# A change to a kernel

A Trainium2 kernel in Tile. Each change is traced through the code before it is run; then its result is given, and at the end why.

## The inputs

From the reference program:

~~~python
D_MODEL = 2048
BATCH = 1
SEQ = 256
DEPTH = 2
CHUNK = 64
Q_BLOCK = 128
D_MIX = D_MODEL
D_POOL = D_MIX // 2
D_DIFF = D_MIX - D_POOL
POOL_WINDOWS = (2, 4, 8, 16)
N_POOL_GROUPS = len(POOL_WINDOWS)
POOL_GROUP_DIM = D_POOL // N_POOL_GROUPS
DIFF_HEADS = 8
DIFF_V_DIM = D_DIFF // DIFF_HEADS
DIFF_QK_DIM = DIFF_V_DIM // 2
D_QK = DIFF_HEADS * 2 * DIFF_QK_DIM
D_IN = 2 * D_POOL + 2 * D_QK + 2 * D_DIFF
ROPE_THETA = 10000.0
EPS = 1e-6
NEG_INF = -1e30
kernel_name = "hybrid_pool_diffattn_sandwich_adaln"
_drawn_inputs = setup_inputs
def setup_inputs(seed: int = 0) -> dict:
    key = jax.random.key(seed)
    ks = jax.random.split(key, 20)
    f32 = jnp.float32
    nrm = lambda k, shape, s: jax.random.normal(k, shape, f32) * s
    x = jax.random.normal(ks[0], (BATCH, SEQ, D_MODEL), f32)
    c = jax.random.normal(ks[1], (BATCH, D_MODEL), f32)
    offset = jax.random.randint(ks[2], (BATCH, 1), 0, 8192, dtype=jnp.int32)
    positions = offset + jnp.arange(SEQ, dtype=jnp.int32)[None, :]
    return {
        "x": x,
        "c": c,
        "positions": positions,
        "w_ada": nrm(ks[3], (DEPTH, D_MODEL, 3 * D_MODEL), 0.1 * D_MODEL ** -0.5),
        "b_ada": nrm(ks[4], (DEPTH, 3 * D_MODEL), 0.01),
        "g_pre": 1.0 + nrm(ks[5], (DEPTH, D_MODEL), 0.02),
        "w_in": nrm(ks[6], (DEPTH, D_MODEL, D_IN), D_MODEL ** -0.5),
        "w_pool": nrm(ks[7], (DEPTH, N_POOL_GROUPS, POOL_GROUP_DIM, POOL_GROUP_DIM), POOL_GROUP_DIM ** -0.5),
        "pool_scale": 1.0 + nrm(ks[8], (DEPTH, D_POOL), 0.02),
        "lambda_q1": nrm(ks[9], (DEPTH, DIFF_QK_DIM), 0.1),
        "lambda_k1": nrm(ks[10], (DEPTH, DIFF_QK_DIM), 0.1),
        "lambda_q2": nrm(ks[11], (DEPTH, DIFF_QK_DIM), 0.1),
        "lambda_k2": nrm(ks[12], (DEPTH, DIFF_QK_DIM), 0.1),
        "subln_g": 1.0 + nrm(ks[13], (DEPTH, DIFF_V_DIM), 0.02),
        "w_out": nrm(ks[14], (DEPTH, D_MIX, D_MODEL), D_MIX ** -0.5),
        "g_post": 1.0 + nrm(ks[15], (DEPTH, D_MODEL), 0.02),
    }
def setup_inputs(seed=0):
    import zlib
    import numpy as np
    out = dict(_drawn_inputs(seed))
    spreads = {}
    factors = {'pool_scale': 3.661, 'lambda_q1': 3.883, 'subln_g': 3.893, 'g_post': 2.684}
    for name, (base, spread) in spreads.items():
        noise = np.random.default_rng([zlib.crc32(name.encode()), seed]).standard_normal(out[name].shape)
        drawn = base * np.exp(spread * noise) if base else spread * noise
        out[name] = __import__('jax').numpy.asarray(drawn.astype(out[name].dtype))
    for name, factor in factors.items():
        out[name] = (out[name] * factor).astype(out[name].dtype)
    return out
~~~

## The kernel

This version passes the check below.

~~~python
import math
from contextlib import ExitStack
import numpy as np
import concourse.bass as bass
import concourse.tile as tile
from concourse import mybir
from concourse._compat import with_exitstack
F32 = mybir.dt.float32
F32R = mybir.dt.float32r
BF16 = mybir.dt.bfloat16
I32 = mybir.dt.int32
AF = mybir.ActivationFunctionType
ALU = mybir.AluOpType
AX = mybir.AxisListType
PSUM = bass.MemoryType.PSUM
DEPTH = 2
S = 256
D = 2048
P = 128
NST = S // P
KT = D // P
NB = 512
H = 8
DQK = 64
HALF = 32
CHUNK = 64
WINDOWS = (2, 4, 8, 16)
EPS = 1e-6
NEG = -1e30
SCALE = 1.0 / math.sqrt(DQK)
LAM_INIT = [0.8 - 0.6 * math.exp(-0.3 * i) for i in range(DEPTH)]
INV_FREQ = (
    1.0, 0.7498942, 0.56234133, 0.4216965, 0.31622776, 0.23713736, 0.17782794, 0.13335215,
    0.1, 0.07498942, 0.056234129, 0.042169649, 0.031622775, 0.023713738, 0.017782794, 0.013335215,
    0.01, 0.0074989423, 0.0056234132, 0.0042169648, 0.0031622779, 0.0023713738, 0.0017782794, 0.0013335215,
    0.001, 0.00074989418, 0.00056234130, 0.00042169649, 0.00031622778, 0.00023713738, 0.00017782794, 0.00013335215,
)
U, GP, Q, K, V, GD = (0, 1), (2, 3), (4, 5), (6, 7), (8, 9), (10, 11)
def _pi_parts():
    hi, lo = 2 * math.pi, 2.4492935982947064e-16
    parts, rem = [], hi
    for _ in range(5):
        q = 2.0 ** (math.floor(math.log2(rem)) - 7)
        p = math.floor(rem / q) * q
        parts.append(p)
        rem -= p
    last = parts[:2] + [(hi - parts[0] - parts[1]) + lo]
    return parts, last
class Unit:
    def __init__(self, w, l, nb, k, first, last, more):
        self.w, self.l, self.nb, self.k = w, l, nb, k
        self.first, self.last, self.more = first, last, more
        self.extras = []
class Kern:
    def __init__(self, ctx, tc, a, out):
        self.tc, self.nc, self.a, self.out = tc, tc.nc, a, out
        pool = lambda name, bufs, **kw: ctx.enter_context(tc.tile_pool(name=name, bufs=bufs, **kw))
        self.cp = pool("cp", 1)
        self.sp = pool("sp", 2)
        self.zp = pool("zp", 12)
        self.hp = pool("hp", 9)
        self.rawp = pool("rawp", 4)
        self.wp = pool("wp", 3)
        self.adap = pool("adap", 3)
        self.tp = pool("tp", 4)
        self.pp = pool("pp", 2)
        self.accp = pool("accp", 4, space=PSUM)
        self.psp = pool("psp", 4, space=PSUM)
        self.dp = pool("dp", 2, space=bass.MemoryType.DRAM)
        self.n = 0
        self.live = 0
    def name(self, s):
        self.n += 1
        return f"{s}{self.n}"
    def t(self, pool, shape, tag, dt=F32, **kw):
        return pool.tile(shape, dt, tag=tag, name=self.name(tag), **kw)
    def ps(self):
        self.live += 1
        return self.t(self.psp, [P, 512], "ps")
    def setup(self):
        nc, a, cp = self.nc, self.a, self.cp
        c_row = [self.t(self.adap, [1, D // 2], "ada") for _ in range(2)]
        for i in range(2):
            nc.sync.dma_start(c_row[i], a["c"][:, i * D // 2 : (i + 1) * D // 2])
        self.pos_i = self.t(cp, [P, NST], "posi", I32)
        nc.sync.dma_start(self.pos_i, a["positions"])
        self.invf = self.t(cp, [P, HALF], "invf")
        nc.sync.dma_start(self.invf, a["invf"])
        self.cols = self.t(cp, [P, DEPTH, 80], "cols")
        nc.sync.dma_start(self.cols, a["cols"])
        self.ident = self.t(cp, [P, P], "ident")
        nc.sync.dma_start(self.ident, a["ident"])
        self.ones = self.t(cp, [1, P], "ones")
        nc.vector.memset(self.ones, 1.0)
        self.halfpi = self.t(cp, [P, 1], "halfpi")
        nc.vector.memset(self.halfpi, math.pi / 2)
        self.ind = self.t(cp, [1, P], "ind", BF16)
        nc.vector.memset(self.ind, 0.0)
        nc.vector.memset(self.ind[:, 0:CHUNK], 1.0)
        self.neg = self.t(cp, [1, CHUNK], "neg", BF16)
        nc.vector.memset(self.neg, NEG)
        self.sqj = self.t(cp, [P, NB], "sqj", BF16)
        self.load_x()
        self.cb = self.t(cp, [P, D], "cb")
        for j in range(4):
            b = self.ps()
            nc.tensor.matmul(b, self.ones, c_row[j // 2][0:1, (j % 2) * 512 : (j % 2 + 1) * 512], start=True, stop=True)
            nc.scalar.copy(self.cb[:, j * 512 : (j + 1) * 512], b)
            if j == 2:
                self.squares(0)
        self.live -= 4
        self.rope_angles()
        self.b1 = self.t(cp, [P, DEPTH, 32], "b1")
        nc.vector.tensor_scalar(self.b1, self.cols[:, :, 16:48], 1.0, None, op0=ALU.add)
        self.mod = [self.t(cp, [P, 2, 48], f"mod{l}") for l in range(DEPTH)]
        self.A = [self.t(cp, [P, KT], f"A{l}") for l in range(DEPTH)]
        self.B = [self.t(cp, [P, KT], f"B{l}") for l in range(DEPTH)]
    def load_x(self):
        self.x = [self.t(self.cp, [P, D], f"x{st}") for st in range(NST)]
        for st in range(NST):
            self.nc.sync.dma_start(self.x[st], self.a["x"][st * P : (st + 1) * P, :])
    def late_setup(self):
        nc, a, cp = self.nc, self.a, self.cp
        self.band = self.t(cp, [P, 4, 272], "band")
        nc.sync.dma_start(self.band, a["band"])
        lam = self.t(self.tp, [P, DEPTH, 4, DQK], "t2")
        nc.sync.dma_start(lam.rearrange("p l v d -> p (l v d)"), a["lam"].partition_broadcast(P))
        for _ in range(self.LAG):
            yield 0
        self.nlam = self.t(cp, [P, DEPTH], "nlam")
        prod = self.t(self.tp, [P, 2 * DEPTH, DQK], "t2")
        for l in range(DEPTH):
            for j in range(2):
                nc.vector.tensor_tensor(prod[:, 2 * l + j, :], lam[:, l, 2 * j, :], lam[:, l, 2 * j + 1, :], op=ALU.mult)
        dots = self.t(self.sp, [P, 2 * DEPTH], "lamdots")
        nc.vector.tensor_reduce(dots, prod, axis=AX.X, op=ALU.add)
        ex = self.t(self.sp, [P, DEPTH, 2], "lamexp")
        nc.scalar.activation(ex.rearrange("p l j -> p (l j)"), dots, AF.Exp)
        for l in range(DEPTH):
            nc.vector.scalar_tensor_tensor(
                self.nlam[:, l : l + 1], ex[:, l, 1:2], LAM_INIT[l], ex[:, l, 0:1], op0=ALU.subtract, op1=ALU.subtract
            )
    def rope_angles(self):
        nc, cp = self.nc, self.cp
        v = nc.vector
        W = NST * HALF
        ft, it = self.t(self.tp, [P, 5, W], "t2"), self.t(self.tp, [P, 2, W], "t2", I32)
        pos = self.t(cp, [P, NST], "posf")
        v.tensor_copy(pos, self.pos_i)
        ang, nf, nh, nl, mag = (ft[:, i, :] for i in range(5))
        ni, hi_i = it[:, 0, :], it[:, 1, :]
        for st in range(NST):
            v.tensor_scalar(ang[:, st * HALF : (st + 1) * HALF], self.invf, pos[:, st : st + 1], None, op0=ALU.mult)
        parts, last = _pi_parts()
        inv = 1.0 / (2 * math.pi)
        sh = 8192.0
        v.tensor_scalar(ni, ang, inv, None, op0=ALU.mult)
        v.tensor_copy(nf, ni)
        v.tensor_scalar(hi_i, nf, 1.0 / sh, None, op0=ALU.mult)
        v.tensor_copy(nh, hi_i)
        v.scalar_tensor_tensor(nl, nh, -sh, nf, op0=ALU.mult, op1=ALU.add)
        terms = [(41000.0 * sh * p, nh, sh * p) for p in parts] + [(sh / 2 * p, nl, p) for p in parts]
        terms.sort(key=lambda z: -z[0])
        for _, n, c in terms:
            v.scalar_tensor_tensor(ang, n, -c, ang, op0=ALU.mult, op1=ALU.add)
        v.tensor_scalar(ni, ang, inv, None, op0=ALU.mult)
        v.tensor_copy(nf, ni)
        for c in last:
            v.scalar_tensor_tensor(ang, nf, -c, ang, op0=ALU.mult, op1=ALU.add)
        v.scalar_tensor_tensor(mag, ang, -1.0, ang, op0=ALU.mult, op1=ALU.max)
        self.mag, self.ang = mag, ang
    def rope_sines(self):
        nc, cp = self.nc, self.cp
        mag, ang = self.mag, self.ang
        self.cos = [self.t(cp, [P, NST, HALF], f"cos{i}") for i in range(2)]
        self.sin = [self.t(cp, [P, NST, 2, HALF], f"sin{i}") for i in range(2)]
        cos, sin = self.cos[1], self.sin[1]
        nc.scalar.activation(cos.rearrange("p s d -> p (s d)"), mag, AF.Sin, bias=self.halfpi, scale=-1.0)
        a3 = ang.rearrange("p (s d) -> p s d", s=NST)
        nc.scalar.activation(sin[:, :, 1, :], a3, AF.Sin)
    def rope_tables(self):
        v, cos, sin = self.nc.vector, self.cos[1], self.sin[1]
        v.tensor_scalar(sin[:, :, 0, :], sin[:, :, 1, :], -1.0, None, op0=ALU.mult)
        v.tensor_scalar(self.cos[0], cos, SCALE, None, op0=ALU.mult)
        v.tensor_scalar(self.sin[0], sin, SCALE, None, op0=ALU.mult)
    def rsqrt(self, ss, n, mul, tag, eng):
        x = self.t(self.sp, [P, n], tag + "x")
        yi = self.t(self.sp, [P, n], tag + "y", I32)
        self.rsqrt_start(x, yi, ss, mul, eng)
        y = yi.bitcast(F32)
        h = self.t(self.sp, [P, n], tag + "h")
        for _ in range(3):
            if eng is self.nc.vector:
                eng.scalar_tensor_tensor(h, y, -0.5, y, op0=ALU.mult, op1=ALU.mult)
                eng.tensor_tensor(h, h, x, op=ALU.mult)
                eng.scalar_tensor_tensor(y, h, 1.5, y, op0=ALU.add, op1=ALU.mult)
            else:
                eng.tensor_tensor(h, y, y, op=ALU.mult)
                eng.tensor_tensor(h, h, x, op=ALU.mult)
                eng.tensor_scalar(h, h, -0.5, 1.5, op0=ALU.mult, op1=ALU.add)
                eng.tensor_tensor(y, y, h, op=ALU.mult)
        return y
    def rsqrt_start(self, x, yi, ss, mul, eng):
        v = self.nc.vector
        eng.tensor_scalar(x, ss, mul, EPS, op0=ALU.mult, op1=ALU.add)
        v.tensor_scalar(yi, x.bitcast(I32), 1, None, op0=ALU.logical_shift_right)
        v.tensor_scalar(yi, yi, -1, 0x5F3759DF, op0=ALU.mult, op1=ALU.add)
    def split(self, src, shape, hi_tag, lo_tag, pool):
        parts = [self.t(pool, shape, tag, F32R) for tag in (hi_tag, lo_tag)]
        self.split_into(*parts, src)
        return parts
    def split_into(self, hi, lo, src):
        self.nc.scalar.copy(hi, src)
        self.nc.vector.tensor_tensor(lo, src, hi.bitcast(F32), op=ALU.subtract)
    def ada_load(self, lead=False):
        if self.to_load:
            l, nt, i = self.to_load.pop(0)
            w = self.t(self.zp, [P, D // 2], "z") if lead else self.t(self.adap, [P, D // 2], "ada")
            self.nc.sync.dma_start(w, self.a["w_ada"][l, nt][:, i * D // 2 : (i + 1) * D // 2])
            self.loaded.append(w)
    def ada(self, l, nt, i, load=True):
        w = self.loaded.pop(0)
        self.nc.vector.scalar_tensor_tensor(
            w, w, 1.0, self.cb[:, i * D // 2 : (i + 1) * D // 2], op0=ALU.mult, op1=ALU.mult,
            accum_out=self.mod[l][:, i, nt : nt + 1],
        )
        if load:
            self.ada_load()
        if i and 16 <= nt < 32:
            self.ab(l, nt - 16)
            self.made[l] = nt - 15
            kp = (nt - 16) // 2
            if nt % 2 and l == self.l and kp not in self.begun:
                self.side.insert(0, self.begin_h(l, kp))
        if i and nt == 47:
            self.side.insert(0, self.gate(l))
    def ab(self, l, kt):
        v = self.nc.vector
        sl, m = slice(kt, kt + 1), self.mod[l]
        sc = slice(16 + kt, 17 + kt)
        v.scalar_tensor_tensor(self.A[l][:, sl], m[:, 0, sc], m[:, 1, sc], self.b1[:, l, sl], op0=ALU.add, op1=ALU.add)
        v.tensor_tensor(self.A[l][:, sl], self.A[l][:, sl], self.cols[:, l, 48 + kt : 49 + kt], op=ALU.mult)
        v.scalar_tensor_tensor(self.B[l][:, sl], m[:, 0, sl], m[:, 1, sl], self.cols[:, l, sl], op0=ALU.add, op1=ALU.add)
    def gate(self, l):
        nc = self.nc
        col = self.t(self.sp, [P, KT], "gcol")
        nc.vector.tensor_tensor(col, self.mod[l][:, 0, 32:48], self.mod[l][:, 1, 32:48], op=ALU.add)
        nc.vector.tensor_tensor(col, col, self.b1[:, l, 16:32], op=ALU.add)
        nc.vector.tensor_tensor(col, col, self.cols[:, l, 64:80], op=ALU.mult)
        yield 1
        b = self.ps()
        nc.tensor.transpose(b[0:KT, 0:P], col, self.ident)
        yield 0
        row = self.t(self.sp, [KT, P], "grow", bufs=1)
        nc.scalar.copy(row, b[0:KT, 0:P])
        self.live -= 1
        far = self.t(self.dp, [1, D], "gate")
        nc.sync.dma_start(far.rearrange("o (k p) -> (o k) p", p=P), row)
        while len(self.cat) < 4 or not self.pooled >= 4:
            yield 0
        self.G = self.t(self.cp, [P, D], "Gw")
        nc.sync.dma_start(self.G, far.partition_broadcast(P))
        self.G_made = True
    def squares(self, st):
        if st == 0:
            self.xss = self.t(self.sp, [P, NST, 4], "xss")
        for j in range(4):
            self.nc.scalar.activation(
                self.sqj, self.x[st][:, j * 512 : (j + 1) * 512], AF.Square, accum_out=self.xss[:, st, j : j + 1]
            )
    def pre_norm(self, eng):
        s1 = self.t(self.sp, [P, NST], "xs1")
        self.nc.vector.tensor_reduce(s1, self.xss, axis=AX.X, op=ALU.add)
        self.xr = self.rsqrt(s1, NST, 1.0 / D, "xr", eng)
        self.begun = set()
    def begin_h(self, l, kp, lead=False):
        self.begun.add(kp)
        return self.make_h(l, kp, lead)
    def make_h(self, l, kp, lead=False):
        nc = self.nc
        eng = nc.vector if lead else nc.gpsimd
        xn = self.t(self.tp, [P, NST, S], "t2")
        for st in range(NST):
            eng.tensor_scalar(xn[:, st, :], self.x[st][:, kp * S : (kp + 1) * S], self.xr[:, st : st + 1], None, op0=ALU.mult)
        yield 1
        b = self.ps()
        for i in range(2):
            for st in range(NST):
                nc.tensor.transpose(b[:, i * S + st * P : i * S + (st + 1) * P], xn[:, st, i * P : (i + 1) * P], self.ident)
        yield 0
        hf = self.t(self.tp, [P, 2, S], "hf", bufs=2)
        parts = [self.t(self.hp, [P, 2, S], tag, F32R) for tag in ("hhi", "hlo")]
        for i in range(2):
            kt = 2 * kp + i
            while kt >= self.made[l]:
                yield 0
            nc.scalar.activation(
                hf[:, i, :], b[:, i * S : (i + 1) * S], AF.Identity,
                bias=self.B[l][:, kt : kt + 1], scale=self.A[l][:, kt : kt + 1],
            )
            if lead:
                self.split_into(*(p[:, i, :] for p in parts), hf[:, i, :])
        self.live -= 1
        if not lead:
            self.split_into(*parts, hf)
        self.h[kp] = parts
    def load(self, u):
        u.raw = self.t(self.rawp, [P, 2, NB], "raw")
        self.nc.sync.dma_start(u.raw, self.a[u.w][u.l, u.nb][:, u.k : u.k + 2, :])
    def mm(self, u, acc, sts=range(NST)):
        nc = self.nc
        hi, lo = u.parts
        kw = {"skip_group_check": True} if u.more else {}
        lh, ll = (self.h if u.w == "w_in" else self.cat)[u.k // 2]
        for i in range(2):
            order = [(st, p) for st in sts for p in ((lh, hi), (lh, lo), (ll, hi))]
            if u is self.units[0]:
                order = [(st, p) for p in ((lh, hi), (ll, hi), (lh, lo)) for st in sts]
            f = u.first and i == 0 and not u.more
            e = u.last and i == 1
            seen = {st: 0 for st in sts}
            for st, (a, b) in order:
                seen[st] += 1
                nc.tensor.matmul(
                    acc[st], a[:, i, st * P : (st + 1) * P], b[:, i, :], start=f and seen[st] == 1, stop=e and seen[st] == 3, **kw
                )
    def accs(self):
        return [self.t(self.accp, [P, NB], "acc") for _ in range(NST)]
    DEEP, RAW, ADA = 2, 4, 3
    BANKS = 4
    TURN = 1
    LATE, LAG = 40, 6
    START = [1, 2]
    RATE = {(0, 0): 0.92, (0, 1): 0.8, (1, 0): 0.8, (1, 1): 1.0}
    ORDER = [Q[0], GD[0], K[0], GD[1], Q[1], GP[0], K[1], GP[1], V[0], U[0], U[1], V[1]]
    def plan(self):
        extras = []
        for l in range(DEPTH):
            for kt in range(KT):
                extras += [(l, nt, i) for nt in (kt, 16 + kt) for i in range(2)]
            extras += [(l, 32 + nt, i) for nt in range(KT) for i in range(2)]
        self.to_load = list(extras)
        units = []
        lead = []
        credit = 0.0
        kp_at = [[None] * 8 for _ in range(DEPTH)]
        def take(to):
            e = extras.pop(0)
            to.append(e)
            if e[2] and 16 <= e[1] < 32 and e[1] % 2:
                kp_at[e[0]][(e[1] - 16) // 2] = len(units) + 3
        while kp_at[0][self.START[0] - 1] is None:
            take(lead)
        for i in range(8):
            if kp_at[0][i]:
                kp_at[0][i] = 0
        for l in range(DEPTH):
            done, ended, visits = [0] * 12, [], []
            if l:
                kp_at[l] = [None if t is None else 0 for t in kp_at[l]]
            while len(ended) < 12:
                for b in range(12):
                    if done[b] == 8:
                        continue
                    av = sum(1 for t in kp_at[l] if t is not None and t <= len(units))
                    if av <= done[b]:
                        while kp_at[l][done[b]] is None:
                            take(units[-1].extras)
                        av = done[b] + 1
                    for kp in range(done[b], av):
                        u = Unit("w_in", l, b, 2 * kp, kp == done[b], kp == av - 1, done[b] > 0)
                        u.end = av == 8
                        units.append(u)
                        credit += self.RATE[l, 0]
                        while credit >= 1 and extras:
                            take(u.extras)
                            credit -= 1
                    done[b] = av
                    if av == 8:
                        ended.append(b)
            block = dict(zip(ended, self.ORDER))
            for u in units:
                if u.w == "w_in" and u.l == l:
                    u.nb = block[u.nb]
            out = [(nb, 0, 4) for nb in range(4)] + [(nb, 4, 8) for nb in (2, 3, 0, 1)]
            for nb, k0, k1 in out:
                if nb == 2 and k0:
                    while extras and extras[0][0] == l:
                        take(units[-2].extras)
                for kp in range(k0, k1):
                    last = kp == k1 - 1 and (k1 == 8 or nb < 2)
                    u = Unit("w_out", l, nb, 2 * kp, kp == 0 or kp == k0 and nb < 2, last, nb < 2 and k0 > 0)
                    u.end = kp == 7
                    units.append(u)
                    credit += self.RATE[l, 1]
                    while credit >= 1 and extras:
                        take(u.extras)
                        credit -= 1
            while l + 1 < DEPTH and kp_at[l + 1][self.START[l + 1] - 1] is None:
                take(units[-9].extras)
        return lead, units
    def run(self):
        lead, self.units = self.plan()
        self.loaded, self.side = [], []
        self.made, self.begun = [0] * DEPTH, set()
        self.l = 0
        self.h, self.cat = {}, {}
        self.at, self.needs, self.pairs, self.turning, self.pools = 0, {}, 0, False, False
        self.setup()
        for i in range(len(lead)):
            if i == len(lead) - 1:
                self.load(self.units[0])
            self.ada_load(True)
        for i in range(1, self.RAW):
            self.load(self.units[i])
            if i <= self.ADA:
                self.ada_load()
        for i, e in enumerate(lead):
            if i == 1:
                self.squares(1)
                self.pre_norm(self.nc.gpsimd)
                self.rope_sines()
            if i == 3:
                for kp in range(self.START[0]):
                    self.side.append(self.begin_h(0, kp, True))
            self.ada(*e, load=False)
            self.advance()
            if i == 4:
                self.rope_tables()
            if i == len(lead) - 2:
                self.nc.scalar.copy(*self.begin_split(0))
        self.end_split(0)
        while self.side:
            self.advance()
        for i in range(1, self.DEEP):
            self.split_unit(i)
        for l in range(DEPTH):
            self.layer(l)
    def split_unit(self, i):
        if i < len(self.units):
            self.nc.scalar.copy(*self.begin_split(i))
            self.end_split(i)
    def begin_split(self, i):
        u = self.units[i]
        u.parts = [self.t(self.wp, [P, 2, NB], tag, F32R) for tag in ("whi", "wlo")]
        return u.parts[0], u.raw
    def end_split(self, i):
        u = self.units[i]
        self.nc.vector.tensor_tensor(u.parts[1], u.raw, u.parts[0].bitcast(F32), op=ALU.subtract)
        if i + self.RAW < len(self.units):
            self.load(self.units[i + self.RAW])
    def advance(self):
        for g in list(self.side):
            if g not in self.needs:
                self.step(g)
            while g in self.needs and self.live + abs(self.needs[g]) <= self.BANKS:
                self.step(g)
                if self.needs.get(g, 0) >= 0:
                    break
    def step(self, g):
        try:
            self.needs[g] = next(g)
        except StopIteration:
            self.needs.pop(g, None)
            self.side.remove(g)
    def drain(self, cond):
        while not cond():
            self.advance()
    def slot(self):
        i = self.at
        u = self.units[i]
        self.split_unit(i + self.DEEP)
        if self.after:
            self.after.pop(0)()
        key = (u.w, u.nb)
        if u.first and key not in self.acc:
            self.preload(i)
        nxt = self.units[i + 1] if i + 1 < len(self.units) else None
        if nxt and u.last and nxt.first and nxt.w == u.w and nxt.l == u.l and nxt.more:
            self.preload(i + 1)
        self.mm(u, self.acc[key])
        self.at += 1
    def beside(self, u):
        self.advance()
        for e in u.extras:
            self.ada(*e)
    def preload(self, i):
        u = self.units[i]
        self.acc[u.w, u.nb] = acc = self.accs()
        if u.more:
            z = self.z if u.w == "w_in" else self.y
            for st in range(NST):
                self.nc.scalar.copy(acc[st], z[u.nb][:, st, :])
    def layer(self, l):
        self.l = l
        if l:
            self.squares(0)
            self.squares(1)
            self.pre_norm(self.nc.vector)
            self.h = {}
            for kp in range(self.made[l] // 2):
                self.side.append(self.begin_h(l, kp, kp < 2))
            self.drain(lambda: 0 in self.h)
        self.load_small(l)
        self.done, self.turned, self.pooled = set(), set(), 0
        self.z, self.y, self.acc, self.after = {}, {}, {}, []
        self.cat = {}
        self.G_made = False
        n = 0
        while self.units[self.at].w == "w_in":
            u = self.units[self.at]
            self.drain(lambda: u.k // 2 in self.h)
            self.slot()
            if u.last:
                self.after.append(lambda u=u: self.end_visit(u))
            self.beside(u)
            n += 1
            if n == self.LATE and l == 0:
                self.side.append(self.late_setup())
            if n == self.LATE + 8:
                self.side.append(self.load_pool_weights(l))
        while self.after:
            self.after.pop(0)()
        self.tail(l)
    def end_visit(self, u):
        nc, nb = self.nc, u.nb
        acc = self.acc.pop(("w_in", nb))
        if u.k // 2 == 0 or nb not in self.z:
            self.z[nb] = self.t(self.zp, [P, NST, NB], "z")
        z = self.z[nb]
        if u.end and nb in Q + K:
            self.rope(nb, acc)
        else:
            for st in range(NST):
                nc.scalar.activation(z[:, st, :], acc[st], AF.Silu if nb in GP + GD and u.end else AF.Copy)
        if u.end:
            self.done.add(nb)
            self.finished(u.l, nb)
    def load_small(self, l):
        nc = self.nc
        self.wps = self.t(self.cp, [P, 8, S], "Gw")
        self.subln = self.t(self.cp, [P, P], "subln")
    def load_pool_weights(self, l):
        nc = self.nc
        nc.sync.dma_start(self.subln, self.a["subln_g"][l : l + 1, :].partition_broadcast(P))
        nc.sync.dma_start(self.wps, self.a["w_pool"][l])
        wp = self.wps.rearrange("p (g c) d -> p g c d", g=4)
        pss = []
        for g in (0, 2):
            pss.append(self.t(self.tp, [P, 2, S], "t2"))
            nc.sync.dma_start(
                pss[-1].rearrange("p g d -> p (g d)"), self.a["pool_scale"][l : l + 1, g * S : (g + 2) * S].partition_broadcast(P)
            )
        for _ in range(self.LAG):
            yield 0
        nc.gpsimd.tensor_scalar(self.subln, self.subln, 1.0 - LAM_INIT[l], None, op0=ALU.mult)
        for g in (0, 2):
            for ct in range(2):
                w = wp[:, g : g + 2, ct, :]
                nc.gpsimd.tensor_tensor(w, w, pss[g // 2], op=ALU.mult)
            yield 0
    def finished(self, l, nb):
        if nb in GD:
            z = self.z[nb]
            for st in range(NST):
                zz = z[:, st, :].rearrange("p (h d) -> p h d", h=4)
                self.nc.gpsimd.tensor_tensor(zz, zz, self.subln.unsqueeze(1).to_broadcast([P, 4, P]), op=ALU.mult)
        for b in range(2):
            if nb in (U[b], GP[b]) and {U[b], GP[b]} <= self.done:
                self.side += [self.pool_group(l, 2 * b), self.pool_group(l, 2 * b + 1)]
            if nb in (Q[b], K[b], V[b], GD[b]) and {Q[b], K[b], V[b], GD[b]} <= self.done:
                self.side += [self.heads(l, 2 * b), self.heads(l, 2 * b + 1)]
    def rope(self, nb, acc):
        nc, v = self.nc, self.nc.vector
        z = self.z[nb]
        self.drain(lambda: not self.turning)
        self.turning = True
        rot = []
        cos, sin = (x[0 if nb in Q else 1] for x in (self.cos, self.sin))
        for st in range(NST):
            zz = acc[st].rearrange("p (g e d) -> p g e d", e=2, d=HALF)
            t1 = self.t(self.tp, [P, 8, 2, HALF], "rt", bufs=3)
            t2 = self.t(self.tp, [P, 8, 2, HALF], "rt", bufs=3)
            cosb = cos[:, st, :].unsqueeze(1).to_broadcast([P, 16, HALF])
            v.tensor_tensor(t1.rearrange("p g e d -> p (g e) d"), zz.rearrange("p g e d -> p (g e) d"), cosb, op=ALU.mult)
            for e in range(2):
                sb = sin[:, st, e, :].unsqueeze(1).to_broadcast([P, 8, HALF])
                v.tensor_tensor(t2[:, :, e, :], zz[:, :, 1 - e, :], sb, op=ALU.mult)
            v.tensor_tensor(t1, t1, t2, op=ALU.add)
            rot.append(t1.rearrange("p g e d -> p (g e d)"))
        def turn():
            for _ in range(self.TURN):
                yield 0
            for st in range(NST):
                yield 1
                b = self.ps()
                for h in range(4):
                    nc.tensor.transpose(b[:, h * P : (h + 1) * P], rot[st][:, h * P : (h + 1) * P], self.ident)
                yield 0
                nc.scalar.copy(z[:, st, :], b)
                self.live -= 1
            self.turning = False
            self.turned.add(nb)
        self.side.insert(0, turn())
    def heads(self, l, hp):
        nc, v, gp = self.nc, self.nc.vector, self.nc.gpsimd
        blk, h0 = hp // 2, 2 * (hp % 2)
        qT, kT, vz, gz = (self.z[i[blk]] for i in (Q, K, V, GD))
        sm = lambda tag, n, dt=F32: self.t(self.sp, [P, n], tag, dt)
        nm, s, rs = sm("nm", 8), sm("s", 8), sm("rs", 8)
        while self.pairs >= 2 or not {Q[blk], K[blk]} <= self.turned:
            yield 0
        self.pairs += 1
        p, bank = [], {}
        for h in range(2):
            yield -2 if h else 2
            c = slice((h0 + h) * P, (h0 + h + 1) * P)
            for m in range(2):
                bank[h, m] = b = self.ps()
                r = slice(m * DQK, (m + 1) * DQK)
                for t, o in ((0, b[:, 0:P]), (1, b[:, P : 3 * P])):
                    nk = (t + 1) * P
                    nc.tensor.matmul(o, qT[r, t, c], kT[r, 0 : t + 1, c], start=True, stop=False)
                    nc.tensor.matmul(o[:, nk - CHUNK : nk], self.ind, self.neg, start=False, stop=True)
            yield 0
            p0 = self.t(self.tp, [P, 2, P], "t1")
            p1 = self.t(self.tp, [P, 2, S], "t2")
            p.append((p0, p1))
            for m in range(2):
                b = bank[h, m]
                parts = ((0, b[:, 0:P]), (1, b[:, P : 3 * P]))
                e = [slice(4 * h + 2 * t + m, 4 * h + 2 * t + m + 1) for t in range(2)]
                for t, o in parts:
                    v.tensor_reduce(nm[:, e[t]], o, axis=AX.X, op=ALU.max, negate=True)
                for t, o in parts:
                    nc.scalar.activation(p[h][t][:, m, :], o, AF.Exp, bias=nm[:, e[t]], accum_out=s[:, e[t]])
                self.live -= 1
        v.reciprocal(rs, s)
        s2 = s.rearrange("p (j m) -> p j m", m=2)
        r2 = rs.rearrange("p (j m) -> p j m", m=2)
        co = sm("co", 4)
        v.scalar_tensor_tensor(co, s2[:, :, 0], self.nlam[:, l : l + 1], r2[:, :, 1], op0=ALU.mult, op1=ALU.mult)
        for h in range(2):
            for t in range(2):
                q = p[h][t]
                a = co[:, 2 * h + t : 2 * h + t + 1]
                v.scalar_tensor_tensor(q[:, 0, :], q[:, 1, :], a, q[:, 0, :], op0=ALU.mult, op1=ALU.add)
        yield 2
        bt = [self.ps() for _ in range(2)]
        for h in range(2):
            for t in range(2):
                for j in range(t + 1):
                    nc.tensor.transpose(bt[h][:, (t + j) * P : (t + j + 1) * P], p[h][t][:, 0, j * P : (j + 1) * P], self.ident)
        self.pairs -= 1
        yield 0
        av = self.ps()
        for h in range(2):
            aT = self.t(self.pp, [P, 3, P], "aT")
            nc.scalar.copy(aT.rearrange("p i q -> p (i q)"), bt[h][:, 0 : 3 * P])
            self.live -= 1
            hs = slice((h0 + h) * P, (h0 + h + 1) * P)
            o = av[:, 2 * h * P : (2 * h + 1) * P]
            nc.tensor.matmul(o, aT[:, 0, :], vz[:, 0, hs], start=True, stop=True)
            o = av[:, (2 * h + 1) * P : (2 * h + 2) * P]
            nc.tensor.matmul(o, aT[:, 1, :], vz[:, 0, hs], start=True, stop=False)
            nc.tensor.matmul(o, aT[:, 2, :], vz[:, 1, hs], start=False, stop=True)
        yield 0
        ss = sm("ass", 4)
        for i in range(4):
            nc.scalar.activation(
                self.sqj[:, i * P : (i + 1) * P], av[:, i * P : (i + 1) * P], AF.Square, scale=rs[:, 2 * i : 2 * i + 1],
                accum_out=ss[:, i : i + 1],
            )
        yf = self.rsqrt(ss, 4, 1.0 / P, "ar", gp)
        f = sm("af", 4)
        gp.tensor_tensor(f, yf, r2[:, :, 0], op=ALU.mult)
        yield 0
        yield 0
        for i in range(4):
            h, t = i // 2, i % 2
            g = gz[:, t, (h0 + h) * P : (h0 + h + 1) * P]
            v.scalar_tensor_tensor(g, av[:, i * P : (i + 1) * P], f[:, i : i + 1], g, op0=ALU.mult, op1=ALU.mult)
        self.live -= 1
        yield from self.make_cat(gz, h0, 4 + hp)
    def make_cat(self, z, c0, kp):
        nc = self.nc
        yield 1
        b = self.ps()
        for i in range(2):
            for st in range(NST):
                nc.tensor.transpose(
                    b[:, i * S + st * P : i * S + (st + 1) * P], z[:, st, (c0 + i) * P : (c0 + i + 1) * P], self.ident
                )
        yield 0
        self.live -= 1
        self.cat[kp] = self.split(b.rearrange("p (i s) -> p i s", i=2), [P, 2, S], "hhi", "hlo", self.hp)
    def pool_group(self, l, g):
        nc = self.nc
        half, gg = g // 2, g % 2
        u, gp = self.z[U[half]], self.z[GP[half]]
        yield 1
        b = self.ps()
        for ct in range(2):
            c = slice((2 * gg + ct) * P, (2 * gg + ct + 1) * P)
            o = b[:, ct * S : (ct + 1) * S]
            bd = self.band[:, g, :]
            nc.tensor.matmul(o[:, P:S], u[:, 1, c], bd[:, P : 2 * P], start=True, stop=False)
            nc.tensor.matmul(o[:, P : P + 16], u[:, 0, c], bd[:, 2 * P : 2 * P + 16], start=False, stop=True)
            nc.tensor.matmul(o[:, 0:P], u[:, 0, c], bd[:, 0:P], start=True, stop=True)
        yield 0
        while self.pools:
            yield 0
        self.pools = True
        pt = self.t(self.tp, [P, 2, S], "hf", bufs=2)
        nc.scalar.copy(pt.rearrange("p c s -> p (c s)"), b)
        self.live -= 1
        yield 1
        m = self.ps()
        for st in range(NST):
            for ct in range(2):
                nc.tensor.matmul(
                    m[:, st * S : (st + 1) * S], pt[:, ct, st * P : (st + 1) * P], self.wps[:, 2 * g + ct, :],
                    start=ct == 0, stop=ct == 1,
                )
        self.pools = False
        self.pooled += 1
        yield 0
        zz = gp[:, :, gg * S : (gg + 1) * S]
        nc.vector.tensor_tensor(zz, m.rearrange("p (t d) -> p t d", t=2), zz, op=ALU.mult)
        self.live -= 1
        yield from self.make_cat(gp, 2 * gg, g)
    def tail(self, l):
        nc, v = self.nc, self.nc.vector
        y = self.y
        yss = self.t(self.sp, [P, NST, 4], "yss")
        def keep(nb):
            acc = self.acc.pop(("w_out", nb))
            y[nb] = self.t(self.zp, [P, NST, NB], "z")
            for st in range(NST):
                nc.scalar.copy(y[nb][:, st, :], acc[st])
        def out(nb):
            acc = self.acc.pop(("w_out", nb))
            y[nb] = self.t(self.zp, [P, NST, NB], "z")
            for st in range(NST):
                nc.scalar.activation(self.sqj[:, 0:NB], acc[st], AF.Square, accum_out=yss[:, st, nb : nb + 1])
                v.tensor_tensor(y[nb][:, st, :], acc[st], self.G[:, nb * NB : (nb + 1) * NB], op=ALU.mult)
        while self.at < len(self.units) and (self.units[self.at].w, self.units[self.at].l) == ("w_out", l):
            u = self.units[self.at]
            self.drain(lambda: u.k // 2 in self.cat)
            if u.end:
                self.drain(lambda: self.G_made)
            self.slot()
            if u.end:
                self.after.append(lambda nb=u.nb: out(nb))
            elif u.last:
                self.after.append(lambda nb=u.nb: keep(nb))
            self.beside(u)
        while self.after:
            self.after.pop(0)()
        s1 = self.t(self.sp, [P, NST], "ys1")
        v.tensor_reduce(s1, yss, axis=AX.X, op=ALU.add)
        r = self.rsqrt(s1, NST, 1.0 / D, "yr", v)
        for st in range(NST):
            for nb in range(4):
                c = slice(nb * NB, (nb + 1) * NB)
                v.scalar_tensor_tensor(self.x[st][:, c], y[nb][:, st, :], r[:, st : st + 1], self.x[st][:, c], op0=ALU.mult, op1=ALU.add)
                if l == DEPTH - 1:
                    nc.sync.dma_start(self.out[st * P : (st + 1) * P, c], self.x[st][:, c])
@with_exitstack
def tile_trunk(ctx: ExitStack, tc: tile.TileContext, a, out):
    ctx.enter_context(tc.manual_schedule())
    Kern(ctx, tc, a, out).run()
def _constants():
    s = np.arange(S)
    band = np.zeros((4, S, S), np.float32)
    for g, w in enumerate(WINDOWS):
        d = s[None, :] - s[:, None]
        cnt = np.minimum(s + 1, w).astype(np.float32)
        band[g] = np.where((d >= 0) & (d < w), np.float32(1) / cnt[None, :], np.float32(0)) - np.eye(S, dtype=np.float32)
    blocks = np.concatenate([band[:, :P, :P], band[:, P:, P:], band[:, :P, P : P + 16]], axis=2)
    return {
        "invf": np.broadcast_to(np.array(INV_FREQ, np.float32), (P, HALF)),
        "ident": np.eye(P, dtype=np.float32),
        "band": blocks.transpose(1, 0, 2),
    }
def kernel(**inputs):
    import concourse.bacc as bacc
    from concourse.bass_utils import run_bass_kernel_spmd
    i = {k: np.asarray(v) for k, v in inputs.items()}
    cols = lambda v: v.reshape(DEPTH, -1, P).transpose(2, 0, 1)
    host = {
        "x": i["x"].reshape(S, D),
        "c": i["c"].reshape(1, D),
        "positions": i["positions"].reshape(NST, P).T,
        "cols": np.concatenate([cols(i["b_ada"]), cols(i["g_pre"]), cols(i["g_post"])], axis=2),
        "lam": np.stack([i[k] for k in ("lambda_q1", "lambda_k1", "lambda_q2", "lambda_k2")], axis=1).reshape(1, -1),
        "subln_g": i["subln_g"],
        "pool_scale": i["pool_scale"],
        "w_ada": i["w_ada"].transpose(0, 2, 1).reshape(DEPTH, 48, P, D),
        "w_in": i["w_in"].reshape(DEPTH, KT, P, 12, NB).transpose(0, 3, 2, 1, 4),
        "w_out": i["w_out"].reshape(DEPTH, KT, P, 4, NB).transpose(0, 3, 2, 1, 4),
        "w_pool": i["w_pool"].reshape(DEPTH, 4, 2, P, S).transpose(0, 3, 1, 2, 4).reshape(DEPTH, P, 8, S),
        **_constants(),
    }
    host = {k: np.ascontiguousarray(v) for k, v in host.items()}
    nc = bacc.Bacc("TRN2", target_bir_lowering=False, num_devices=1)
    arrays, args = {}, {}
    for k, v in host.items():
        arrays[f"in_{k}"] = v
        args[k] = nc.dram_tensor(f"in_{k}", v.shape, mybir.dt.from_np(v.dtype), kind="ExternalInput").ap()
    out = nc.dram_tensor("out_0", (S, D), F32, kind="ExternalOutput").ap()
    with tile.TileContext(nc) as tc:
        tile_trunk(tc, args, out)
    r = run_bass_kernel_spmd(nc, [arrays], core_ids=[0])
    return np.asarray(r.results[0]["out_0"]).reshape(1, S, D)
~~~

## The check

Each version is built for the chip and then run in the instruction-level simulator with its race detector on. The run must end, and the outputs must be finite and agree with the reference within bounds. A version can fail by a data race, a semaphore race, a deadlock, NaN or inf, wrong values, a read of memory that it has not written, or a refusal by the build. The simulator fills memory that was never written with NaN and refuses most reads of bytes that still belong to an earlier tile. Tile gives a tile its slot at its first write; tiles of one tag take their slots in the order in which the code first writes them, while other ready work may be reordered; a deadlock over slots is found when the kernel is built.

## Change 1, to the kernel above

~~~diff
--- before.py
+++ after.py
@@ -275,6 +275,7 @@
         self.begun = set()
     def begin_h(self, l, kp, lead=False):
         self.begun.add(kp)
+        self.leading += lead
         return self.make_h(l, kp, lead)
     def make_h(self, l, kp, lead=False):
         nc = self.nc
@@ -288,6 +289,8 @@
             for st in range(NST):
                 nc.tensor.transpose(b[:, i * S + st * P : i * S + (st + 1) * P], xn[:, st, i * P : (i + 1) * P], self.ident)
         yield 0
+        while self.leading and not lead:
+            yield 0
         hf = self.t(self.tp, [P, 2, S], "hf", bufs=2)
         parts = [self.t(self.hp, [P, 2, S], tag, F32R) for tag in ("hhi", "hlo")]
         for i in range(2):
@@ -299,9 +302,14 @@
                 bias=self.B[l][:, kt : kt + 1], scale=self.A[l][:, kt : kt + 1],
             )
             if lead:
-                self.split_into(*(p[:, i, :] for p in parts), hf[:, i, :])
+                hi, lo = (p[:, i, :] for p in parts)
+                nc.scalar.copy(hi, hf[:, i, :])
+                yield 0
+                nc.vector.tensor_tensor(lo, hf[:, i, :], hi.bitcast(F32), op=ALU.subtract)
         self.live -= 1
-        if not lead:
+        if lead:
+            self.leading -= 1
+        else:
             self.split_into(*parts, hf)
         self.h[kp] = parts
     def load(self, u):
@@ -402,7 +410,7 @@
     def run(self):
         lead, self.units = self.plan()
         self.loaded, self.side = [], []
-        self.made, self.begun = [0] * DEPTH, set()
+        self.made, self.begun, self.leading = [0] * DEPTH, set(), 0
         self.l = 0
         self.h, self.cat = {}, {}
         self.at, self.needs, self.pairs, self.turning, self.pools = 0, {}, 0, False, False
~~~

### Trace

1. Hunks in order.
 - `begin_h` gains `self.leading += lead`: a Python counter, no memory.
 - `make_h` gains `while self.leading and not lead: yield 0` after the transposes and before `hf` (tag hf, 2 slots) and `parts` (tags hhi/hlo, 9 slots each) are made. One PSUM bank of `psp` is held meanwhile.
 - For a lead generator, `split_into` becomes `nc.scalar.copy(hi, ...)`, `yield 0`, then the vector subtract into `lo`.
 - `self.leading -= 1` at a lead's end; the others still call `split_into`.
 - `run` sets `self.leading` to 0.

2. Names and operands. `self.leading` is set in `run` before `self.setup()`, and the first `begin_h` comes at i == 3 of the lead loop, so it exists. Adding True or False to an int is legal, and `pre_norm` resets only `self.begun`. `hi, lo = (p[:, i, :] for p in parts)` unpacks two slices [128, 256] of F32R tiles. The copy and the subtract have the same operands that `split_into` received: `hi.bitcast(F32)`, `hf[:, i, :]`, everything in SBUF. The name `parts` still holds the full tiles for `self.h[kp] = parts`. No operand is of a new kind.

3. Layer 0, by hand. `START[0]` is 1. `plan` takes extras until (0, 17, 1), so `lead` has 8 entries: nt 0, 0, 16, 16, 1, 1, 17, 17. At i=3 one lead generator is appended and leading = 1. `ada(0,16,1)` calls `ab` and sets made = 1. `advance` runs the first step (xn) and then, with live 0, takes one bank: live 1.
 - i=4: `hf`, `parts`, kt 0 < 1, activation, hi copy, yield.
 - i=5: lo for i=0 is subtracted; kt 1 >= 1, yield.
 - i=6: yields again; then `begin_split(0)` and its scalar copy.
 - i=7: `ab` for kt 1, made = 2; activation and hi copy for i=1, yield.
 After the loop, `end_split(0)`, then `while self.side` runs the last subtract, live 0, leading 0, h[0] set.
 Could `mm` of unit 0 precede lo[:, 1]? The drain `while self.side: self.advance()` finishes the generator before any layer runs, and `self.h[kp]` is assigned only after both subtracts.

4. Does `ada` start a second generator for kp 0 at i=7? It tests `kp not in self.begun`, and 0 was added at i=3, after `pre_norm` reset the set at i=1. No duplicate arises, so leading cannot stay raised through an abandoned one.

5. Later layer 0 generators come from `begin_h(l, kp)` with lead False. They meet leading = 0 and fall straight through; their instruction sequence is as before.

6. Layer 1 entry. Layer 0 w_in consumes about 0.92 * 96 = 88 extras, all that are left after the 8 leads. The w_out part takes about 51 of layer 1's, four per kt, so made[1] is about 12, and kp 0 to 5 begin. kp 0 and 1 are leads (leading = 2), at the front of `side`. Are older generators ahead of them, holding banks? The tail drained on every `cat` entry and on `G_made`, which `gate` sets as its last act; `make_cat` sets `cat` as the last act of the heads and pool groups. The late generators started in w_in have completed many advances earlier. So side holds only these six and live is 0.

7. The advances there.
 - First: lead0 xn, bank, live 1; lead1 live 2; n2 live 3; n3 live 4; n4 and n5 write xn and stop at need 1. Tag t2 receives six tiles in four slots: #5 and #6 replace #1 and #2, whose transposes were already emitted. No later slot request stands before n4's transposes.
 - Second: lead0 takes hf #1, lead1 hf #2, each with activation and hi copy for i=0. n2 and n3 see leading 2 and yield. n4 fails 4+1 <= 4.
 - Third: both leads write lo[:,0], then activate and copy i=1.
 - Fourth: lead0 writes lo[:,1], live 3, leading 1, h[0] set; lead1 likewise, live 2, leading 0; n2 runs through on hf #3, live 1; n3 on hf #4, live 0; n4 and n5 take banks.

8. Is there a circular wait of Python generators: leads needing a bank while non-leads hold four and wait on leading? The leads precede them in the list and took their banks in the first advance, in step 7. Afterwards a lead needs 0, and 4+0 <= 4 lets it step. Its made test holds because `range(self.made[l] // 2)` only starts complete pairs. The gate therefore opens at the fourth advance.

9. Circular wait over the hf slots: both slots now stay occupied across yields. A third hf tile written between lead0's hi copy and its deferred subtract would wait on a release queued behind it. Non-leads are barred by `while self.leading and not lead`. The other user of tag hf is `pt` in `pool_group`; in layer 1 it starts only after U and GP end, long after the leads. In layer 0 the single lead ends before any unit runs. Closed by the new gate and by the drain on `0 in self.h`, which returns only after the fourth advance, where lead1 also ends.

10. hhi/hlo slots. First writes of hhi are lead0, lead1, n2...; of hlo lead0, lead1, n2...: the same order in both tags. The slots they replace held layer 0's h and cat tiles, whose matmuls were all emitted before `layer(1)`. Nine slots cover eight h tiles.

11. PSUM. Bank `b` of a lead is read by the second activation later than before, while `self.live -= 1` still follows that read. No other generator draws the bank: live counts it. Transposes of one generator fill its whole bank before any read of it, and Tile orders different engines on one bank. `av = self.ps()` in `heads`, taken without a need, does not run beside leads.

12. Data across the yield. Between hi copy and subtract, hf[:, i] is not rewritten: i=1 writes the other half. Hi is not written again. Tile tracks the vector read after the scalar write, so the semaphores follow from the accesses; the separated emission adds no untracked dependency. The scalar stream merely gets lead1's work between.

13. Weighing. The values are the same arithmetic on the same operands; only emission order moves. The riskiest new access is the deferred read of `hf[:, i, :]` and `hi` in the subtract while hf has two slots. It is closed by `while self.leading and not lead: yield 0`, with leading reaching 0 in the fourth advance. The forecast is a version that ends and agrees with the reference.

Verdict before the run: it passes the check (chance of passing: 95 in 100).

### Result

The version passed the check.

## Why change 1 passed

A near version deadlocked:

~~~text
DeadlockException: Deadlock detected!
Tile raw922_4191 (needed by I-4192, InstDMACopy from kernel.py::312) is waiting for a slot of tag 'raw' of pool 'rawp' (bufs=4); all of that tag's slots are held by raw879_3995, raw884_4021, raw888_4045, raw892_4066.
Tile hf915_4170 (needed by I-4173, InstActivation from kernel.py::297) is waiting for a slot of tag 'hf' of pool 'tp' (bufs=2); all of that tag's slots are held by hf909_4160, hf912_4165.
Tile t21161_5333 (needed by I-5334, InstTensorScalarPtr from kernel.py::284) is waiting for a slot of tag 't2' of pool 'tp' (bufs=4); all of that tag's slots are held by t21014_4628, t21063_4863, t21112_5098, t2962_4388.
[cut]
~~~

From that version to this one:

~~~diff
--- before.py
+++ after.py
@@ -276,4 +276,5 @@
     def begin_h(self, l, kp, lead=False):
         self.begun.add(kp)
+        self.leading += lead
         return self.make_h(l, kp, lead)
     def make_h(self, l, kp, lead=False):
@@ -289,4 +290,6 @@
                 nc.tensor.transpose(b[:, i * S + st * P : i * S + (st + 1) * P], xn[:, st, i * P : (i + 1) * P], self.ident)
         yield 0
+        while self.leading and not lead:
+            yield 0
         hf = self.t(self.tp, [P, 2, S], "hf", bufs=2)
         parts = [self.t(self.hp, [P, 2, S], tag, F32R) for tag in ("hhi", "hlo")]
@@ -305,5 +308,7 @@
                 nc.vector.tensor_tensor(lo, hf[:, i, :], hi.bitcast(F32), op=ALU.subtract)
         self.live -= 1
-        if not lead:
+        if lead:
+            self.leading -= 1
+        else:
             self.split_into(*parts, hf)
         self.h[kp] = parts
@@ -406,5 +411,5 @@
         lead, self.units = self.plan()
         self.loaded, self.side = [], []
-        self.made, self.begun = [0] * DEPTH, set()
+        self.made, self.begun, self.leading = [0] * DEPTH, set(), 0
         self.l = 0
         self.h, self.cat = {}, {}
~~~

The risk lies in tag `hf` with `bufs=2` at the start of layer 1. Two leads are at the head of `side`, and each now stops at the new `yield 0` after its first scalar copy, holding an `hf` tile that its second activation has yet to fill. Kp 2 follows them in the same `advance`. Without a gate it emits its own activation into a third `hf` tile at that point. `tc.manual_schedule()` keeps ScalarE's instructions in the order in which the kernel wrote them, so that activation stands ahead of both leads' second activations. The slot can be released only after those and the later subtracts, so the queue blocks itself.

The near version's message fits: `hf915_4170`, needed by `I-4173, InstActivation`, waits while `hf909_4160` and `hf912_4165` hold both slots. These are likely kp 2 and the two leads. The `raw` and `t2` waits are likely consequences.

The version that passed counts leads in `begin_h` and holds others at `while self.leading and not lead:`. `self.leading -= 1` runs only after a lead's last subtract is emitted, so the third `hf` request comes after everything that frees a slot. The leads stand first in `side` and already hold their banks, so the Python wait ends too.

On a chip. No chip run of this version is shown, and a pass in the simulator leaves that open.

The trace in hindsight. Step 9 decided it, naming exactly the near version's deadlock and the gate that bars it.

Step 6 is false: "The w_out part takes about 51 of layer 1's". `out` gives 32 units in layer 0; at 0.8, plus the 0.32 credit left over, 25 extras are taken. So "made[1] is about 12, and kp 0 to 5 begin" should be 6, and kp 0 to 2.

Step 7 inherits this: "n3 live 4; n4 and n5 write xn" describes generators that do not start there. Live peaks at 3, three t2 tiles are used, and "live 3, leading 1" should be live 2. The wait in step 9 needs only one non-lead, so its conclusion stands.

The run settles the doubts about slot cycles and the generator wait, in the checker only.

To carry over. When a yield is put between the writes and last reads of a tile in a two-slot tag, check which other generator can request a third tile in the same pass, and that it is held until the last read of an earlier tile has been emitted.
